# A change to a kernel

A Trainium2 kernel in Tile for eight cores. Each change is traced through the code before it is run; then its result is given, and at the end why.

## The inputs

From the reference program:

~~~python
D_MODEL = 1024
BATCH = 1
SEQ = 512
DEPTH = 1
N_META = 16
N_HEADS = 16
N_KV_HEADS = 4
HEAD_DIM = 64
Q_GROUP = N_HEADS // N_KV_HEADS
WINDOW = 128
BLOCK = 128
SSM_WIDTH = D_MODEL // 2
SSM_GROUP_CH = 16
SSM_GROUPS = SSM_WIDTH // SSM_GROUP_CH
SSM_STATE = 64
N_DIR = 2
DT_MIN = 1e-3
DT_MAX = 1e-1
D_FF = 2816
EPS = 1e-6
NEG = -1e30
ATTN_Q = N_HEADS * HEAD_DIM
ATTN_KV = N_KV_HEADS * HEAD_DIM
SPLITS = [ATTN_Q, ATTN_Q + ATTN_KV, ATTN_Q + 2 * ATTN_KV,
          ATTN_Q + 2 * ATTN_KV + SSM_WIDTH,
          ATTN_Q + 2 * ATTN_KV + SSM_WIDTH + D_MODEL]
IN_COLS = ATTN_Q + 2 * ATTN_KV + SSM_WIDTH + 2 * D_MODEL
kernel_name = "hybrid_s5_swa_macaron_encoder"
~~~

The reference program's inputs, by name, type and shape, before any split over the cores:

~~~text
x: bfloat16 [1, 512, 1024]
meta_tokens: bfloat16 [16, 1024]
ffn1_norm: bfloat16 [1, 1024]
ffn1_w_gate: bfloat16 [1, 1024, 2816]
ffn1_w_up: bfloat16 [1, 1024, 2816]
ffn1_w_down: bfloat16 [1, 2816, 1024]
mix_norm: bfloat16 [1, 1024]
w_in: bfloat16 [1, 1024, 4096]
ssm_lam_re: bfloat16 [1, 2, 32, 64]
ssm_lam_im: bfloat16 [1, 2, 32, 64]
ssm_log_dt: bfloat16 [1, 2, 32]
ssm_b_re: bfloat16 [1, 2, 32, 64, 16]
ssm_b_im: bfloat16 [1, 2, 32, 64, 16]
ssm_c_re: bfloat16 [1, 2, 32, 16, 64]
ssm_c_im: bfloat16 [1, 2, 32, 16, 64]
ssm_d: bfloat16 [1, 512]
ssm_w_glu: bfloat16 [1, 512, 512]
attn_sink: bfloat16 [1, 16]
w_branch_ssm: bfloat16 [1, 512, 1024]
w_branch_attn: bfloat16 [1, 1024, 1024]
w_out: bfloat16 [1, 1024, 1024]
ffn2_norm: bfloat16 [1, 1024]
ffn2_w_gate: bfloat16 [1, 1024, 2816]
ffn2_w_up: bfloat16 [1, 1024, 2816]
ffn2_w_down: bfloat16 [1, 2816, 1024]
final_norm: bfloat16 [1024]
~~~

## The kernel

This version passes the check below. Parts that the changes do not touch are left out, as marked.

~~~python
import numpy as np
from concourse import mybir
import concourse.bass as bass
AF = mybir.ActivationFunctionType
ALU = mybir.AluOpType
BF = mybir.dt.bfloat16
F32 = mybir.dt.float32
G = [list(range(8))]
ALLC = ("core_a", "core_b", "hbm")
FF = 352
FT = [(0, 128), (128, 128), (256, 96)]
EPS = 1e-6
def input_shard_spec():
    s = {}
    for n in ("ffn1", "ffn2"):
        s[n + "_w_gate"] = (None, None, ALLC)
        s[n + "_w_up"] = (None, None, ALLC)
        s[n + "_w_down"] = (None, ALLC, None)
    for n in ("ssm_lam_re", "ssm_lam_im", "ssm_log_dt", "ssm_b_re", "ssm_b_im", "ssm_c_re", "ssm_c_im"):
        s[n] = (None, None, ALLC)
    s["ssm_d"] = (None, ALLC)
    s["attn_sink"] = (None, ALLC)
    return s
def _tables():
# ... lines 25 to 39 left out
    q = np.arange(128)[:, None]
    def variant(rs):
        cols = []
        for r in rs:
            rel = r * 64 + np.arange(64) - 128
            d = np.abs(q - rel[None, :]).astype(np.float32)
            cols.append(np.where(d <= 128, d, np.float32(1e30)))
        return np.concatenate(cols + [np.zeros((128, 17), np.float32)], 1)
# ... lines 48 to 50 left out
def kernel(tc, ins, outs):
    nc = tc.nc
    out = outs[0]
    V, S, P, T, SP = nc.vector, nc.scalar, nc.gpsimd, nc.tensor, nc.sync
    ctab, ftab, dtab, stab = _tables()
    with tc.sbuf_pool(name="sb", bufs=1) as pool, tc.psum_pool(name="ps", bufs=1) as pp:
        cur = [pool]
        work = [None]
        def phase(nm):
            if work[0] is not None:
                work[0].__exit__(None, None, None)
            work[0] = None
            if nm:
                work[0] = tc.sbuf_pool(name=nm, bufs=1, reuse_waits="tile")
                cur[0] = work[0].__enter__()
        phase("ph1")
        def sb(shape, dt, name, tag=None):
            return pool.tile(shape, dt, name=name, tag=tag or name)
        def sw(shape, dt, name, tag=None, bufs=1):
            return cur[0].tile(shape, dt, name=name, tag=tag or name, bufs=bufs)
        def psA(name, shape=(128, 512), dt=F32):
            return pp.tile(list(shape), dt, name=name, tag="A", bufs=4)
        def psB(name, shape=(128, 512), dt=F32):
            return pp.tile(list(shape), dt, name=name, tag="B", bufs=2)
        def psC(name, shape=(128, 512), dt=F32):
            return pp.tile(list(shape), dt, name=name, tag="C", bufs=2)
        pid = SP.partition_id()
        x = ins["x"][0]
        meta = ins["meta_tokens"]
        xt = {}
        def load_x(hf):
            for rh in range(2):
                t = sw([128, 1024], BF, f"xt{hf}{rh}")
                xt[hf, rh] = t
                for r in range(4):
                    row = 64 * (4 * rh + r) + 32 * hf
                    (SP if r % 2 == 0 else S).dma_start(out=t[32 * r:32 * r + 32, :], in_=x[row:row + 32, :])
        const_b = nc.inline_tensor(ctab, name="ctab")
        const_f = nc.inline_tensor(ftab, name="ftab")
        const_d = nc.inline_tensor(dtab, name="dtab")
        const_s = nc.inline_tensor(stab, name="stab")
        load_x(0)
        xm = sw([16, 1024], BF, "xm")
        mv = meta.rearrange("(r h) c -> h r c", h=2)
        for hf in range(2):
            S.dma_start(out=xm[8 * hf:8 * hf + 8, :], in_=mv[hf])
        cb = sb([128, 276], BF, "cb")
        S.dma_start(out=cb[:], in_=const_b[:, :])
        ident = cb[:, 0:128]
        halfi = cb[:, 128:256]
        g1 = sb([128, 8], BF, "g1")
        S.dma_start(out=g1[:], in_=ins["ffn1_norm"][0].rearrange("(k p) -> p k", p=128))
        w = {}
        def load_ffn(n):
            wg = sb([128, 8, FF], BF, n + "g", tag="wgate")
            wu = sb([128, 8, FF], BF, n + "u", tag="wup")
            wd = sb([128, 3, 1024], BF, n + "d", tag="wdown")
            w[n] = (wg, wu, wd)
            gsrc = ins[n + "_w_gate"][0].rearrange("(k p) n -> p k n", p=128)
            usrc = ins[n + "_w_up"][0].rearrange("(k p) n -> p k n", p=128)
            for k in range(0, 8, 2):
                SP.dma_start(out=wg[:, k:k + 2, :], in_=gsrc[:, k:k + 2, :])
            for k in range(0, 8, 2):
                SP.dma_start(out=wu[:, k:k + 2, :], in_=usrc[:, k:k + 2, :])
        def load_down(n):
            wd = w[n][2]
            for i, (o, m) in enumerate(FT):
                for c in range(2):
                    SP.dma_start(out=wd[0:m, i, 512 * c:512 * c + 512], in_=ins[n + "_w_down"][0, o:o + m, 512 * c:512 * c + 512])
        load_ffn("ffn1")
        load_x(1)
        load_down("ffn1")
        xo = []
        for hf in range(2):
            t = sw([33, 1024], BF, f"xo{hf}")
            SP.dma_start(out=t[0:32, :], in_=x[bass.ds(pid * 64 + 32 * hf, 32), :])
            SP.dma_start(out=t[32:33, :], in_=meta[bass.ds(pid * 2 + hf, 1), :])
            xo.append(t)
        rawC = sw([128, 128], BF, "rawC")
        rawL = sw([8, 128], BF, "rawL")
        dtb = sw([128, 4], BF, "dtb")
        Bt = sw([128, 2, 4, 16], BF, "Bt")
        for ri, (cn, bn, ln) in enumerate((("ssm_c_re", "ssm_b_re", "ssm_lam_re"), ("ssm_c_im", "ssm_b_im", "ssm_lam_im"))):
            for d in range(2):
                SP.dma_start(out=rawC[64 * ri:64 * ri + 64, 64 * d:64 * d + 64], in_=ins[cn][0, d].rearrange("g c p -> (g c) p"))
                SP.dma_start(out=Bt[64 * d:64 * d + 64, ri, :, :], in_=ins[bn][0, d].rearrange("g p c -> p g c"))
                SP.dma_start(out=rawL[4 * ri:4 * ri + 4, 64 * d:64 * d + 64], in_=ins[ln][0, d])
        for d in range(2):
            SP.dma_start(out=dtb[64 * d:64 * d + 64, :], in_=ins["ssm_log_dt"][0, d].partition_broadcast(64))
        dcol = sb([32, 2], BF, "dcol")
        SP.dma_start(out=dcol[:], in_=ins["ssm_d"][0].rearrange("(a q) -> q a", q=32))
        cf = sb([128, 130], F32, "cf")
        SP.dma_start(out=cf[:], in_=const_f[:, :])
        g2 = sb([128, 8], BF, "g2")
        SP.dma_start(out=g2[:], in_=ins["mix_norm"][0].rearrange("(k p) -> p k", p=128))
        g3 = sb([128, 8], BF, "g3")
        SP.dma_start(out=g3[:], in_=ins["ffn2_norm"][0].rearrange("(k p) -> p k", p=128))
# ... lines 148 to 151 left out
        SP.dma_start(out=slope[:], in_=const_s[0, bass.ds(pid * 2, 2)].partition_broadcast(128))
        sink = sb([128, 2], BF, "sink")
        SP.dma_start(out=sink[:], in_=ins["attn_sink"][0].partition_broadcast(128))
        win = ins["w_in"][0].rearrange("(k p) n -> p k n", p=128)
        wk = sb([128, 8, 128], BF, "wkv")
        SP.dma_start(out=wk[:, :, 0:64], in_=win[:, :, bass.ds((pid // 2) * 64 + 1024, 64)])
        SP.dma_start(out=wk[:, :, 64:128], in_=win[:, :, bass.ds((pid // 2) * 64 + 1280, 64)])
        wuu = sb([128, 8, 64], BF, "wuu")
        SP.dma_start(out=wuu[:], in_=win[:, :, bass.ds(pid * 64 + 1536, 64)])
        wq = sb([128, 8, 128], BF, "wq")
        SP.dma_start(out=wq[:], in_=win[:, :, bass.ds(pid * 128, 128)])
# ... lines 163 to 168 left out
        for k in range(4):
            SP.dma_start(out=wglu[:, k, :], in_=src[:, k, :])
        def load_sq(nm, kk):
            t = (sw if nm == "w_out" else sb)([128, kk, 1024], BF, nm)
            s_ = ins[nm][0].rearrange("(k p) n -> p k n", p=128)
            for k in range(kk):
                for c in range(2):
                    SP.dma_start(out=t[:, k, 512 * c:512 * c + 512], in_=s_[:, k, 512 * c:512 * c + 512])
            return t
# ... lines 178 to 181 left out
        mhalf = sb([128, 64], F32, "mhalf")
        P.memset(mhalf[:], -0.5)
        cnt = [0]
        def copy(o, i):
            cnt[0] += 1
            if cnt[0] % 2:
                S.copy(o, i)
            else:
                V.tensor_copy(o, i)
        HX = sw([128, 2, 8, 8, 33], BF, "HX", tag="HX")
        def norm_rows(t, n, nm, use_act):
            xn = sw([128, 1024], BF, "xn" + nm, tag="xn", bufs=2)
            ss = sb([128, 1], F32, "ss" + nm)
            if use_act:
                S.activation(out=xn[0:n, :], in_=t[0:n, :], func=AF.Square, accum_out=ss[0:n, :])
            else:
                V.scalar_tensor_tensor(out=xn[0:n, :], in0=t[0:n, :], scalar=1.0, in1=t[0:n, :], op0=ALU.mult, op1=ALU.mult, accum_out=ss[0:n, :])
            ms = sb([128, 1], F32, "ms" + nm)
            V.tensor_scalar(out=ms[0:n, :], in0=ss[0:n, :], scalar1=1.0 / 1024, scalar2=EPS, op0=ALU.mult, op1=ALU.add)
            rs = sb([128, 1], F32, "rs" + nm)
            P.tensor_tensor(out=rs[0:n, :], in0=ms[0:n, :], in1=mhalf[0:n, 0:1], op=ALU.pow)
            V.tensor_scalar(out=xn[0:n, :], in0=t[0:n, :], scalar1=rs[0:n, 0:1], scalar2=None, op0=ALU.mult)
            return xn
        def x_tile(hf, rh, use_act):
            xn = norm_rows(xt[hf, rh], 128, f"{hf}{rh}", use_act)
            pt = psA(f"pt{hf}{rh}", (128, 8, 128), BF)
            for k in range(8):
                T.transpose(out=pt[:, k, :], in_=xn[:, 128 * k:128 * k + 128], identity=ident)
            for k2 in range(2):
                V.tensor_tensor(out=HX[:, hf, 4 * k2:4 * k2 + 4, 4 * rh:4 * rh + 4, 0:32],
                                in0=pt[:, 4 * k2:4 * k2 + 4, :].rearrange("p k (r l) -> p k r l", l=32),
                                in1=g1[:, 4 * k2:4 * k2 + 4].unsqueeze(2).unsqueeze(3).broadcast_to([128, 4, 4, 32]), op=ALU.mult)
        def meta_tile():
            xn = norm_rows(xm, 16, "m", True)
            pt = psA("ptm", (128, 8, 16), BF)
            for k in range(8):
                T.transpose(out=pt[:, k, :], in_=xn[0:16, 128 * k:128 * k + 128], identity=ident[0:16, 0:16])
            for hf in range(2):
                V.tensor_tensor(out=HX[:, hf, :, :, 32], in0=pt[:, :, 8 * hf:8 * hf + 8],
                                in1=g1[:].unsqueeze(2).broadcast_to([128, 8, 8]), op=ALU.mult)
        x_tile(0, 0, True)
        x_tile(0, 1, False)
        meta_tile()
        def gate_up(n, hf, rhs, N):
            wg, wu, _ = w[n]
            acts = []
            for i, (o, m) in enumerate(FT):
                pg = psA(f"pg{n}{hf}{i}")
                for k in range(8):
                    T.matmul(pg[0:m, 0:N], lhsT=wg[:, k, o:o + m], rhs=rhs(k), start=(k == 0), stop=(k == 7))
                sg = pool.tile([128, 264], BF, name=f"sg{n}{hf}{i}", tag="sg", bufs=3)
                S.activation(out=sg[0:m, 0:N], in_=pg[0:m, 0:N], func=AF.Silu)
                pu = psA(f"pu{n}{hf}{i}")
                for k in range(8):
                    T.matmul(pu[0:m, 0:N], lhsT=wu[:, k, o:o + m], rhs=rhs(k), start=(k == 0), stop=(k == 7))
                a = pool.tile([128, 264], BF, name=f"act{n}{hf}{i}", tag="act", bufs=6)
                V.tensor_tensor(out=a[0:m, 0:N], in0=pu[0:m, 0:N], in1=sg[0:m, 0:N], op=ALU.mult)
                acts.append(a)
            return acts
        def ffn1_half(hf):
            acts = gate_up("ffn1", hf, lambda k: HX[:, hf, k, :, :].rearrange("p r l -> p (r l)"), 264)
            wd = w["ffn1"][2]
            part = sw([128, 8, 8, 33], BF, f"part{hf}", tag=f"part{hf}")
            for c in range(8):
                pd = psB(f"pd{hf}{c}")
                for i, (o, m) in enumerate(FT):
                    T.matmul(pd[:, 0:264], lhsT=wd[0:m, i, 128 * c:128 * c + 128], rhs=acts[i][0:m, 0:264], start=(i == 0), stop=(i == 2))
                copy(part[:, :, c, :], pd[:, 0:264].rearrange("p (s l) -> p s l", l=33))
            recv = sw([128, 8, 264], BF, f"recv{hf}", tag=f"recv{hf}")
            with tc.collective(replica_groups=G, shared_outs=[recv[:]], sems=1) as cc:
                inc = cc.remote_dma_broadcast_einops(recv[:], part[:].rearrange("p s c l -> p s (c l)"), remote_sem=cc.sems[0], rearrange="R p S f -> S p R f")
                cc.wait_inc(cc.sems[0], inc, acquire=[recv[:]])
            return recv
        h1T = sb([128, 2, 8, 33], F32, "h1T")
        hnO = sb([128, 2, 8, 33], BF, "hnO")
        HN = []
        def rms_T(hps, L, gcol, dst, nm):
            sq = pool.tile([128, 8, 64], BF, name="sq" + nm, tag="sq", bufs=2)
# ... lines 260 to 263 left out
            ms = pool.tile([128, 64], F32, name="msT" + nm, tag="msT", bufs=2)
            V.tensor_scalar(out=ms[:, 0:L], in0=pss[:, 0:L], scalar1=1.0 / 1024, scalar2=EPS, op0=ALU.mult, op1=ALU.add)
            rs = pool.tile([128, 64], F32, name="rsT" + nm, tag="rsT", bufs=2)
            P.tensor_tensor(out=rs[:, 0:L], in0=ms[:, 0:L], in1=mhalf[:, 0:L], op=ALU.pow)
            hg = pool.tile([128, 8, 64], F32, name="hg" + nm, tag="hg", bufs=2)
            V.tensor_tensor(out=hg[:, :, 0:L], in0=hps, in1=gcol[:].unsqueeze(2).broadcast_to([128, 8, L]), op=ALU.mult)
            V.tensor_tensor(out=dst, in0=hg[:, :, 0:L], in1=rs[:, 0:L].unsqueeze(1).broadcast_to([128, 8, L]), op=ALU.mult)
        def mid_half(hf, recv):
            ph = psC(f"ph{hf}")
            for c in range(8):
                T.matmul(ph[:, 33 * c:33 * c + 33], lhsT=xo[hf][0:33, 128 * c:128 * c + 128], rhs=ident[0:33, 0:33], start=(c == 0), stop=False)
            for r in range(8):
                T.matmul(ph[:, 0:264], lhsT=halfi, rhs=recv[:, r, :], start=False, stop=(r == 7))
            hv = ph[:, 0:264].rearrange("p (c l) -> p c l", l=33)
            rms_T(hv, 33, g2, hnO[:, hf, :, :], f"m{hf}")
            S.copy(h1T[:, hf, :, :], hv)
            with tc.collective(replica_groups=G, shared_outs=[HN[hf][:]], sems=1) as cc:
                inc = cc.remote_dma_broadcast_einops(HN[hf][:].rearrange("p r c l -> p r (c l)"), hnO[:, hf, :, :].rearrange("p c l -> p (c l)"), remote_sem=cc.sems[0], repeat="R p f -> S p R f")
                cc.wait_inc(cc.sems[0], inc, acquire=[HN[hf][:]])
        KT = sb([128, 8, 64], BF, "KT")
        VT = sb([128, 8, 64], BF, "VT")
        VMt = sb([128, 16], BF, "VMt")
        KM = sb([128, 17], BF, "KM")
        P.memset(KM[:, 16:17], 0.0)
        QT = sb([128, 8, 64], BF, "QT")
        Um = sb([128, 2, 2, 4, 33], BF, "Um")
        def proj_u(hf):
            pu = psA(f"pU{hf}")
            for gp in range(2):
                for k in range(8):
                    for s4 in range(4):
                        T.matmul(pu[32 * s4:32 * s4 + 32, 64 * gp:64 * gp + 64], lhsT=wuu[:, k, 32 * gp:32 * gp + 32],
                                 rhs=HN[hf][:, :, k, s4:32:4], start=(k == 0), stop=(k == 7), tile_position=(0, 32 * s4))
            for gp in range(2):
                for k in range(8):
                    for e in range(2):
                        s4 = 2 * e + hf
                        T.matmul(pu[32 * s4:32 * s4 + 32, 128 + 4 * gp:132 + 4 * gp], lhsT=wuu[:, k, 32 * gp:32 * gp + 32],
                                 rhs=HN[hf][:, e::2, k, 32], start=(k == 0), stop=(k == 7), tile_position=(0, 32 * s4))
            for m in range(2):
                for e in range(2):
                    s4 = 2 * e + hf
                    pr = slice(32 * s4, 32 * s4 + 32)
                    V.tensor_scalar(out=Um[pr, m, :, :, 0], in0=pu[pr, 128:136].rearrange("p (g a) -> p g a", g=2),
                                    scalar1=maskf[pr, m:m + 1], scalar2=None, op0=ALU.mult)
                for gp in range(2):
                    o = Um[:, m, gp, :, 1:33].rearrange("p a (R h q) -> p R h q a", h=2, q=2)[:, :, hf]
                    i_ = pu[:, 64 * gp:64 * gp + 64].rearrange("p (R q a) -> p R q a", q=2, a=4)
                    if m == 0:
                        V.tensor_scalar(out=o, in0=i_, scalar1=maskf[:, m:m + 1], scalar2=None, op0=ALU.mult)
                    else:
                        S.activation(out=o, in_=i_, func=AF.Copy, scale=maskf[:, m:m + 1])
        def proj_kv(hf):
            pk = psA(f"pK{hf}")
            for k in range(8):
                T.matmul(pk[:, 0:264], lhsT=wk[:, k, :], rhs=HN[hf][:, :, k, :], start=(k == 0), stop=(k == 7))
            kx = pk[0:64, 0:264].rearrange("p (r l) -> p r l", l=33)
            vx = pk[64:128, 0:264].rearrange("p (r l) -> p r l", l=33)
            hs = slice(32 * hf, 32 * hf + 32)
            S.copy(KT[0:64, :, hs], kx[:, :, 0:32])
            V.tensor_copy(KT[64:128, :, hs], kx[:, :, 0:32])
            V.tensor_copy(VT[64:128, :, hs], vx[:, :, 0:32])
            S.copy(KM[0:64, 8 * hf:8 * hf + 8], kx[:, :, 32])
            V.tensor_copy(KM[64:128, 8 * hf:8 * hf + 8], kx[:, :, 32])
            V.tensor_copy(VMt[64:128, 8 * hf:8 * hf + 8], vx[:, :, 32])
        def proj_q(hf):
            pq = psA(f"pQ{hf}")
            for k in range(8):
                T.matmul(pq[:, 0:256], lhsT=wq[:, k, :], rhs=HN[hf][:, :, k, 0:32], start=(k == 0), stop=(k == 7))
            S.activation(out=QT[:, :, 32 * hf:32 * hf + 32], in_=pq[:, 0:256].rearrange("p (r l) -> p r l", l=32), func=AF.Copy, scale=-0.125)
        maskf = sb([128, 2], F32, "maskf")
        V.tensor_copy(maskf[:], cb[:, 256:258])
        CX = sb([128, 2, 4, 256], BF, "CX")
        TT = sb([128, 2, 448], BF, "TT")
        BL = sb([128, 2, 2, 4, 128], BF, "BL")
        Ej = sb([128, 2, 33, 4], F32, "Ej")
        Pj = sb([128, 2, 33, 4], F32, "Pj")
        R16 = sb([128, 2, 4, 33], F32, "R16")
        W = sb([128, 264], F32, "W")
        def ssm_setup():
            ptc = psC("ptc", (128, 128), BF)
            T.transpose(out=ptc[:], in_=rawC[:], identity=ident)
            CT = sw([128, 2, 4, 16], F32, "CT")
            V.tensor_copy(CT[:].rearrange("p a b c -> p (a b c)"), ptc[:])
            ptl = psC("ptl", (128, 8), BF)
            T.transpose(out=ptl[:], in_=rawL[0:8, :], identity=ident[0:8, 0:8])
            lam = sw([128, 2, 4], F32, "lam")
            V.tensor_copy(lam[:].rearrange("p a b -> p (a b)"), ptl[:])
            n4 = [0]
            def t4(nm=None):
                n4[0] += 1
                return sw([128, 4], F32, f"q4_{n4[0]}")
            def tt(a, b, op):
                o = t4()
                V.tensor_tensor(out=o[:], in0=a, in1=b, op=op)
                return o[:]
            def ts(a, s1, op0, s2=None, op1=None):
                o = t4()
                if op1 is None:
                    V.tensor_scalar(out=o[:], in0=a, scalar1=s1, scalar2=None, op0=op0)
                else:
                    V.tensor_scalar(out=o[:], in0=a, scalar1=s1, scalar2=s2, op0=op0, op1=op1)
                return o[:]
            def act(a, f, scale=1.0):
                o = t4()
                S.activation(out=o[:], in_=a, func=f, scale=scale)
                return o[:]
# ... lines 371 to 374 left out
            ea = act(a, AF.Exp)
            r16 = act(a, AF.Exp, 16.0)
            tah = act(a, AF.Tanh, 0.5)
            n = ts(th, float(1.0 / (2 * np.pi)), ALU.mult)
            n = ts(n, 12582912.0, ALU.add)
            n = ts(n, -12582912.0, ALU.add)
            c1 = 6.28125
            c2 = float(2 * np.pi - 6.28125)
# ... lines 383 to 395 left out
            LP = sw([128, 2, 17, 4], F32, "LP")
# ... lines 397 to 407 left out
            BB = sw([128, 2, 4, 16], F32, "BB")
            u1 = sw([128, 2, 4, 16], F32, "u1")
            u2 = sw([128, 2, 4, 16], F32, "u2")
            def b16(v):
                return v.unsqueeze(2).broadcast_to([128, 4, 16])
            for ri in range(2):
                V.tensor_tensor(out=u1[:, ri], in0=Bt[:, ri], in1=b16(fr), op=ALU.mult)
                V.tensor_tensor(out=u2[:, ri], in0=Bt[:, ri], in1=b16(fi), op=ALU.mult)
            V.tensor_tensor(out=BB[:, 0], in0=u1[:, 0], in1=u2[:, 1], op=ALU.subtract)
            V.tensor_tensor(out=BB[:, 1], in0=u1[:, 1], in1=u2[:, 0], op=ALU.add)
            Bz = sw([128, 2, 4, 32], BF, "Bz")
            P.memset(Bz[:], 0.0)
            for g in range(4):
                o = 16 * (g % 2)
                V.tensor_copy(Bz[:, 0, g, o:o + 16], BB[:, 0, g, :])
                V.tensor_scalar(out=Bz[:, 1, g, o:o + 16], in0=BB[:, 1, g, :], scalar1=-1.0, scalar2=None, op0=ALU.mult)
            c1t = sw([128, 2, 16, 4], F32, "c1t")
            c2t = sw([128, 2, 16, 4], F32, "c2t")
            def double(tab, m, cntm):
                for tmp, part_ in ((c1t, 0), (c2t, 1)):
                    V.tensor_tensor(out=tmp[:, :, 0:cntm, :].rearrange("p r k g -> p r k g"), in0=tab[:, :, 1:1 + cntm, :],
                                    in1=tab[:, part_, m:m + 1, :].unsqueeze(1).broadcast_to([128, 2, cntm, 4]), op=ALU.mult)
                V.tensor_tensor(out=tab[:, 0, m + 1:m + 1 + cntm, :], in0=c1t[:, 0, 0:cntm, :], in1=c2t[:, 1, 0:cntm, :], op=ALU.subtract)
                V.tensor_tensor(out=tab[:, 1, m + 1:m + 1 + cntm, :], in0=c1t[:, 1, 0:cntm, :], in1=c2t[:, 0, 0:cntm, :], op=ALU.add)
            for m in (1, 2, 4, 8):
                double(LP, m, m)
            LPr = sw([128, 2, 17, 4], F32, "LPr")
            for ri in range(2):
                V.tensor_copy(LPr[:, ri, :, :], LP[:, ri, ::-1, :])
            er, ei = cs, sn
            for _ in range(4):
                nr = tt(tt(er, er, ALU.mult), tt(ei, ei, ALU.mult), ALU.subtract)
                ei = ts(tt(er, ei, ALU.mult), 2.0, ALU.mult)
                er = nr
# ... lines 442 to 452 left out
            V.memset(R16[0:64, :, :, 0], 0.0)
            V.memset(R16[64:128, :, :, 32], 0.0)
            V.memset(W[:], 0.0)
            CL = sw([128, 2, 4, 17 * 16], BF, "CL")
            v1 = sb([128, 4, 17, 16], F32, "v1", tag="HN0")
            v2 = sb([128, 4, 17, 16], F32, "v2", tag="HN1")
            LPo = sw([128, 2, 17, 4], F32, "LPo")
            V.tensor_copy(LPo[0:64], LP[0:64])
            V.tensor_copy(LPo[64:128], LPr[64:128])
            def bc(v):
                return v.unsqueeze(2).broadcast_to([128, 4, 17, 16])
            def bl(v):
                return v.rearrange("p k g -> p g k").unsqueeze(3).broadcast_to([128, 4, 17, 16])
            for ri in range(2):
                V.tensor_tensor(out=v1[:], in0=bc(CT[:, ri]), in1=bl(LPo[:, 0]), op=ALU.mult)
                V.tensor_tensor(out=v2[:], in0=bc(CT[:, 1 - ri]), in1=bl(LPo[:, 1]), op=ALU.mult)
                V.tensor_tensor(out=CL[:, ri].rearrange("p g (k c) -> p g k c", c=16), in0=v1[:], in1=v2[:], op=ALU.subtract if ri == 0 else ALU.add)
            CLT = sw([128, 2, 4, 31 * 16], BF, "CLT")
            P.memset(CLT[:], 0.0)
            for ri in range(2):
                V.tensor_copy(CLT[0:64, ri, :, 240:496], CL[0:64, ri, :, 0:256])
                V.tensor_copy(CLT[64:128, ri, :, 0:256], CL[64:128, ri, :, 16:272])
                sgn = 1.0 if ri == 0 else -1.0
                V.tensor_scalar(out=CX[0:64, ri], in0=CL[0:64, ri, :, 16:272], scalar1=sgn, scalar2=None, op0=ALU.mult)
                V.tensor_scalar(out=CX[64:128, ri], in0=CL[64:128, ri, :, 0:256], scalar1=sgn, scalar2=None, op0=ALU.mult)
            Dm = sw([128, 2, 496], BF, "Dm")
            P.memset(Dm[:], 0.0)
            dcf = sw([32, 2], F32, "dcf")
            V.tensor_copy(dcf[:], dcol[:])
            for gp in range(2):
                V.tensor_scalar(out=Dm[0:32, gp, 240:256], in0=cb[0:32, 260:276], scalar1=dcf[:, gp:gp + 1], scalar2=None, op0=ALU.mult)
            for gp in range(2):
                pT = psB(f"pT{gp}")
                for idx in range(5):
                    for s4 in range(4):
                        o = (3 - s4) * 16
                        if idx < 4:
                            e, ri = idx // 2, idx % 2
                            l, r = Bz[:, ri, 2 * gp + e, :], CLT[:, ri, 2 * gp + e, o:o + 448]
                        else:
                            l, r = ident[:, 0:32], Dm[:, gp, o:o + 448]
                        T.matmul(pT[32 * s4:32 * s4 + 32, 0:448], lhsT=l, rhs=r, start=(idx == 0), stop=(idx == 4), tile_position=(0, 32 * s4))
                copy(TT[:, gp, :], pT[:, 0:448])
            LBB = sw([128, 2, 2, 4, 128], BF, "LBB")
            LBo = sw([128, 2, 16, 4], F32, "LBo")
            V.tensor_copy(LBo[0:64], LPr[0:64, :, 1:17, :])
            V.tensor_copy(LBo[64:128], LP[64:128, :, 0:16, :])
            for gp in range(2):
                for ri in range(2):
                    y1 = v1[:, 0:2, 0:16, :].rearrange("p e s c -> p s e c")
                    y2 = v2[:, 0:2, 0:16, :].rearrange("p e s c -> p s e c")
                    def bb(v):
                        return v[:, 2 * gp:2 * gp + 2, :].unsqueeze(1).broadcast_to([128, 16, 2, 16])
                    def lb(v):
                        return v[:, :, 2 * gp:2 * gp + 2].unsqueeze(3).broadcast_to([128, 16, 2, 16])
                    V.tensor_tensor(out=y1, in0=bb(BB[:, ri]), in1=lb(LBo[:, 0]), op=ALU.mult)
                    V.tensor_tensor(out=y2, in0=bb(BB[:, 1 - ri]), in1=lb(LBo[:, 1]), op=ALU.mult)
                    V.tensor_tensor(out=LBB[:, ri, gp].rearrange("p a (s e c) -> p (a s) e c", e=2, c=16), in0=y1, in1=y2, op=ALU.subtract if ri == 0 else ALU.add)
            for ri in range(2):
                pl = psC(f"pl{ri}", (128, 8, 128), BF)
                for i in range(8):
                    T.transpose(out=pl[:, i, :], in_=LBB[:, ri, i // 4, i % 4, :], identity=ident)
                copy(BL[:, ri].rearrange("p a b c -> p (a b) c"), pl[:])
        VAR = [(0, 401, 6), (401, 273, 4), (674, 273, 4)]
        def bias_setup():
            dist = sw([128, 947], BF, "dist")
            S.dma_start(out=dist[:], in_=const_d[:, :])
            sf = sb([128, 2], F32, "sf")
            V.tensor_scalar(out=sf[:], in0=sink[:], scalar1=-1.0, scalar2=None, op0=ALU.mult)
            for h in range(2):
                V.tensor_scalar(out=bias[:, h, :], in0=dist[:], scalar1=slope[:, h:h + 1], scalar2=None, op0=ALU.mult)
                for o, n, _ in VAR:
                    V.tensor_copy(bias[:, h, o + n - 1:o + n], sf[:, h:h + 1])
        def v_setup():
            pv = psA("pv", (128, 5, 64), BF)
            for b in range(4):
                T.transpose(out=pv[:, b, :], in_=VT[64:128, 2 * b:2 * b + 2, :].rearrange("p r l -> p (r l)"), identity=ident[64:128, 64:128])
            T.transpose(out=pv[0:16, 4, :], in_=VMt[64:128, :], identity=ident[64:128, 64:128])
            V.tensor_copy(Vk[:], pv[:, 0:4, :])
            V.tensor_copy(Vm[:], pv[0:16, 4, :])
        def attn_block(b):
# ... lines 534 to 538 left out
            for h in range(2):
# ... lines 540 to 544 left out
                s = cur[0].tile([128, 401], F32, name=f"s{b}{h}", tag="s", bufs=3)
                mn = cur[0].tile([128, 1], F32, name=f"mn{b}{h}", tag="mn", bufs=3)
                V.tensor_tensor_reduce(out=s[:, 0:n], in0=ps[:, 0:n], in1=bias[:, h, o:o + n], scale=1.0, scalar=3.0e38, op0=ALU.add, op1=ALU.min, accum_out=mn[:])
                p = cur[0].tile([128, 401], BF, name=f"p{b}{h}", tag="p", bufs=3)
                sm = cur[0].tile([128, 1], F32, name=f"sm{b}{h}", tag="sm", bufs=3)
                S.activation(out=p[:, 0:n], in_=s[:, 0:n], func=AF.Exp, scale=-1.0, bias=mn[:], accum_out=sm[:])
                rc = cur[0].tile([128, 1], F32, name=f"rc{b}{h}", tag="rc", bufs=3)
                V.reciprocal(out=rc[:], in_=sm[:])
                pn = cur[0].tile([128, 400], BF, name=f"pn{b}{h}", tag="pn", bufs=3)
# ... lines 554 to 558 left out
                pT = cur[0].tile([128, 4, 128], BF, name=f"pT{b}{h}", tag="pTs", bufs=4)
# ... lines 560 to 570 left out
        def ssm_main():
# ... lines 572 to 577 left out
            def tab(t, i):
                return t[:, i].rearrange("p j g -> p g j")
# ... lines 580 to 597 left out
            for gp in range(2):
                py = psA(f"pyS{gp}")
                for e in range(2):
                    o = py[0:32, 256 * e:256 * e + 256]
                    for a in range(4):
                        T.matmul(o, lhsT=Um[:, e, gp, a, 1:33], rhs=TT[:, gp, (12 - 4 * a) * 16:(12 - 4 * a) * 16 + 256], start=(a == 0), stop=False)
                    for ri in range(2):
                        T.matmul(o, lhsT=X[:, ri, 2 * gp + e, 1:33], rhs=CX[:, ri, 2 * gp + e, :], start=False, stop=(ri == 1))
                for e in range(2):
                    S.activation(out=z[:, :, 2 * gp + e, :], in_=py[0:32, 256 * e:256 * e + 256].rearrange("p (t c) -> p t c", c=16), func=AF.Gelu_apprx_tanh)
            zz = sw([64, 512], BF, "zz")
            with tc.collective(replica_groups=G, shared_outs=[zz[:]], sems=1) as cc:
# ... lines 610 to 614 left out
        def gates():
            for dst, off, nm in ((tgs, 0, "s"), (tga, 1024, "a")):
                pg = psB("pgt" + nm)
                for c in range(8):
                    for k in range(8):
                        T.matmul(pg[:, 64 * c:64 * c + 64], lhsT=wgt[:, k, off + 128 * c:off + 128 * c + 128], rhs=hnO[:, :, k, 0:32], start=(k == 0), stop=(k == 7))
                S.activation(out=dst[:].rearrange("p c l -> p (c l)"), in_=pg[:], func=AF.Tanh, scale=0.5)
        ssm_setup()
        r0 = ffn1_half(0)
        x_tile(1, 0, True)
        x_tile(1, 1, False)
        HN += [sb([128, 8, 8, 33], BF, f"HN{hf}") for hf in range(2)]
        mid_half(0, r0)
        r1 = ffn1_half(1)
        proj_u(0)
        proj_kv(0)
        proj_q(0)
        mid_half(1, r1)
        phase("ph2")
        bias = sw([128, 2, 947], F32, "bias")
        Vk = sw([128, 4, 64], BF, "Vk")
        Vm = sw([16, 64], BF, "Vm")
        yT = sw([128, 512], BF, "yT")
        X = sw([128, 2, 4, 33], BF, "X")
        z = sw([32, 16, 4, 16], BF, "z")
        bias_setup()
        wout = load_sq("w_out", 8)
        load_ffn("ffn2")
        load_down("ffn2")
        gates()
        proj_u(1)
# ... lines 646 to 665 left out
        S.activation(out=tgl[:], in_=pgl[:, 0:256], func=AF.Tanh, scale=0.5)
        ys = sw([128, 4, 64], BF, "ys")
        V.scalar_tensor_tensor(out=ys[:].rearrange("p c l -> p (c l)"), in0=tgl[:], scalar=1.0, in1=zT[:].rearrange("p c l -> p (c l)"), op0=ALU.add, op1=ALU.mult)
# ... lines 669 to 673 left out
        V.scalar_tensor_tensor(out=mA[:], in0=tgs[:].rearrange("p c l -> p (c l)"), scalar=1.0, in1=p1[:], op0=ALU.add, op1=ALU.mult)
# ... lines 675 to 679 left out
        V.scalar_tensor_tensor(out=mB[:], in0=tga[:].rearrange("p c l -> p (c l)"), scalar=1.0, in1=p2[:], op0=ALU.add, op1=ALU.mult)
        mg = sw([128, 8, 64], BF, "mg")
        V.scalar_tensor_tensor(out=mg[:].rearrange("p c l -> p (c l)"), in0=mA[:], scalar=0.5, in1=mB[:], op0=ALU.mult, op1=ALU.add)
# ... lines 683 to 687 left out
        for hf in range(2):
# ... lines 689 to 691 left out
        for hf in range(2):
            rms_T(h2T[:, :, 32 * hf:32 * hf + 32], 32, g3, hn2[:, hf, :, :], f"f{hf}")
        for hf in range(2):
# ... lines 695 to 702 left out
        V.tensor_tensor(out=h2l[:], in0=h2T[:], in1=h2h[:], op=ALU.subtract)
# ... lines 704 to 718 left out
        def final_half(hf, rd):
# ... lines 720 to 729 left out
            sqf = pool.tile([128, 256], BF, name=f"sqf{hf}", tag="sqf")
# ... lines 731 to 755 left out
~~~

## The check

Each version is built for the chip and then run in the instruction-level simulator with its race detector on. The run must end, and the outputs must be finite and agree with the reference within bounds. A version can fail by a data race, a semaphore race, a deadlock, NaN or inf, wrong values, a read of memory that it has not written, or a refusal by the build. The simulator fills memory that was never written with NaN and refuses most reads of bytes that still belong to an earlier tile. Tile gives a tile its slot at its first write; tiles of one tag take their slots in the order in which the code first writes them, while other ready work may be reordered; a deadlock over slots is found when the kernel is built.

## Change 1, to the kernel above

~~~diff
--- before.py
+++ after.py
@@ -78,13 +78,12 @@
         x = ins["x"][0]
         meta = ins["meta_tokens"]
         xt = {}
+        xv = x.rearrange("(r h l) c -> h r l c", h=2, l=32)
         def load_x(hf):
             for rh in range(2):
                 t = sw([128, 1024], BF, f"xt{hf}{rh}")
                 xt[hf, rh] = t
-                for r in range(4):
-                    row = 64 * (4 * rh + r) + 32 * hf
-                    (SP if r % 2 == 0 else S).dma_start(out=t[32 * r:32 * r + 32, :], in_=x[row:row + 32, :])
+                (SP if rh == 0 else S).dma_start(out=t[:], in_=xv[hf, 4 * rh:4 * rh + 4])
         const_b = nc.inline_tensor(ctab, name="ctab")
         const_f = nc.inline_tensor(ftab, name="ftab")
         const_d = nc.inline_tensor(dtab, name="dtab")
@@ -92,8 +91,7 @@
         load_x(0)
         xm = sw([16, 1024], BF, "xm")
         mv = meta.rearrange("(r h) c -> h r c", h=2)
-        for hf in range(2):
-            S.dma_start(out=xm[8 * hf:8 * hf + 8, :], in_=mv[hf])
+        S.dma_start(out=xm[:], in_=mv)
         cb = sb([128, 276], BF, "cb")
         S.dma_start(out=cb[:], in_=const_b[:, :])
         ident = cb[:, 0:128]
@@ -101,23 +99,34 @@
         g1 = sb([128, 8], BF, "g1")
         S.dma_start(out=g1[:], in_=ins["ffn1_norm"][0].rearrange("(k p) -> p k", p=128))
         w = {}
-        def load_ffn(n):
+        def load_ffn(n, step):
             wg = sb([128, 8, FF], BF, n + "g", tag="wgate")
             wu = sb([128, 8, FF], BF, n + "u", tag="wup")
             wd = sb([128, 3, 1024], BF, n + "d", tag="wdown")
             w[n] = (wg, wu, wd)
             gsrc = ins[n + "_w_gate"][0].rearrange("(k p) n -> p k n", p=128)
             usrc = ins[n + "_w_up"][0].rearrange("(k p) n -> p k n", p=128)
-            for k in range(0, 8, 2):
-                SP.dma_start(out=wg[:, k:k + 2, :], in_=gsrc[:, k:k + 2, :])
-            for k in range(0, 8, 2):
-                SP.dma_start(out=wu[:, k:k + 2, :], in_=usrc[:, k:k + 2, :])
+            for k in range(0, 8, step):
+                SP.dma_start(out=wg[:, k:k + step, :], in_=gsrc[:, k:k + step, :])
+            for k in range(0, 8, step):
+                SP.dma_start(out=wu[:, k:k + step, :], in_=usrc[:, k:k + step, :])
         def load_down(n):
             wd = w[n][2]
             for i, (o, m) in enumerate(FT):
-                for c in range(2):
-                    SP.dma_start(out=wd[0:m, i, 512 * c:512 * c + 512], in_=ins[n + "_w_down"][0, o:o + m, 512 * c:512 * c + 512])
-        load_ffn("ffn1")
+                SP.dma_start(out=wd[0:m, i, :], in_=ins[n + "_w_down"][0, o:o + m, :])
+        load_ffn("ffn1", 4)
+        rawC = sw([128, 2, 64], BF, "rawC")
+        rawL = sw([8, 2, 64], BF, "rawL")
+        dtb = sw([128, 4], BF, "dtb")
+        Bt = sw([128, 2, 4, 16], BF, "Bt")
+        for ri, ln in enumerate(("ssm_lam_re", "ssm_lam_im")):
+            S.dma_start(out=rawL[4 * ri:4 * ri + 4], in_=ins[ln][0].rearrange("d g p -> g d p"))
+        for d in range(2):
+            S.dma_start(out=dtb[64 * d:64 * d + 64, :], in_=ins["ssm_log_dt"][0, d].partition_broadcast(64))
+        for ri, (cn, bn) in enumerate((("ssm_c_re", "ssm_b_re"), ("ssm_c_im", "ssm_b_im"))):
+            S.dma_start(out=rawC[64 * ri:64 * ri + 64], in_=ins[cn][0].rearrange("d g c p -> (g c) d p"))
+            for d in range(2):
+                S.dma_start(out=Bt[64 * d:64 * d + 64, ri], in_=ins[bn][0, d].rearrange("g p c -> p g c"))
         load_x(1)
         load_down("ffn1")
         xo = []
@@ -126,17 +135,6 @@
             SP.dma_start(out=t[0:32, :], in_=x[bass.ds(pid * 64 + 32 * hf, 32), :])
             SP.dma_start(out=t[32:33, :], in_=meta[bass.ds(pid * 2 + hf, 1), :])
             xo.append(t)
-        rawC = sw([128, 128], BF, "rawC")
-        rawL = sw([8, 128], BF, "rawL")
-        dtb = sw([128, 4], BF, "dtb")
-        Bt = sw([128, 2, 4, 16], BF, "Bt")
-        for ri, (cn, bn, ln) in enumerate((("ssm_c_re", "ssm_b_re", "ssm_lam_re"), ("ssm_c_im", "ssm_b_im", "ssm_lam_im"))):
-            for d in range(2):
-                SP.dma_start(out=rawC[64 * ri:64 * ri + 64, 64 * d:64 * d + 64], in_=ins[cn][0, d].rearrange("g c p -> (g c) p"))
-                SP.dma_start(out=Bt[64 * d:64 * d + 64, ri, :, :], in_=ins[bn][0, d].rearrange("g p c -> p g c"))
-                SP.dma_start(out=rawL[4 * ri:4 * ri + 4, 64 * d:64 * d + 64], in_=ins[ln][0, d])
-        for d in range(2):
-            SP.dma_start(out=dtb[64 * d:64 * d + 64, :], in_=ins["ssm_log_dt"][0, d].partition_broadcast(64))
         dcol = sb([32, 2], BF, "dcol")
         SP.dma_start(out=dcol[:], in_=ins["ssm_d"][0].rearrange("(a q) -> q a", q=32))
         cf = sb([128, 130], F32, "cf")
@@ -188,6 +186,18 @@
                 S.copy(o, i)
             else:
                 V.tensor_copy(o, i)
+        I32 = mybir.dt.int32
+        def rsqrt(dst, v, shape, nm):
+            y = pool.tile(shape, F32, name="ry" + nm, tag="ry", bufs=2)
+            u = pool.tile(shape, F32, name="ru" + nm, tag="ru", bufs=2)
+            yv = y[:, 0:v.shape[1]]
+            uv = u[:, 0:v.shape[1]]
+            V.tensor_scalar(out=yv.bitcast(I32), in0=v.bitcast(I32), scalar1=1, scalar2=None, op0=ALU.logical_shift_right)
+            V.tensor_scalar(out=yv.bitcast(I32), in0=yv.bitcast(I32), scalar1=-1, scalar2=0x5F3759DF, op0=ALU.mult, op1=ALU.add)
+            for i in range(3):
+                V.tensor_tensor(out=uv, in0=yv, in1=yv, op=ALU.mult)
+                V.scalar_tensor_tensor(out=uv, in0=uv, scalar=-0.5, in1=v, op0=ALU.mult, op1=ALU.mult)
+                V.scalar_tensor_tensor(out=dst if i == 2 else yv, in0=uv, scalar=1.5, in1=yv, op0=ALU.add, op1=ALU.mult)
         HX = sw([128, 2, 8, 8, 33], BF, "HX", tag="HX")
         def norm_rows(t, n, nm, use_act):
             xn = sw([128, 1024], BF, "xn" + nm, tag="xn", bufs=2)
@@ -219,9 +229,6 @@
             for hf in range(2):
                 V.tensor_tensor(out=HX[:, hf, :, :, 32], in0=pt[:, :, 8 * hf:8 * hf + 8],
                                 in1=g1[:].unsqueeze(2).broadcast_to([128, 8, 8]), op=ALU.mult)
-        x_tile(0, 0, True)
-        x_tile(0, 1, False)
-        meta_tile()
         def gate_up(n, hf, rhs, N):
             wg, wu, _ = w[n]
             acts = []
@@ -264,7 +271,7 @@
             ms = pool.tile([128, 64], F32, name="msT" + nm, tag="msT", bufs=2)
             V.tensor_scalar(out=ms[:, 0:L], in0=pss[:, 0:L], scalar1=1.0 / 1024, scalar2=EPS, op0=ALU.mult, op1=ALU.add)
             rs = pool.tile([128, 64], F32, name="rsT" + nm, tag="rsT", bufs=2)
-            P.tensor_tensor(out=rs[:, 0:L], in0=ms[:, 0:L], in1=mhalf[:, 0:L], op=ALU.pow)
+            rsqrt(rs[:, 0:L], ms[:, 0:L], [128, 64], nm)
             hg = pool.tile([128, 8, 64], F32, name="hg" + nm, tag="hg", bufs=2)
             V.tensor_tensor(out=hg[:, :, 0:L], in0=hps, in1=gcol[:].unsqueeze(2).broadcast_to([128, 8, L]), op=ALU.mult)
             V.tensor_tensor(out=dst, in0=hg[:, :, 0:L], in1=rs[:, 0:L].unsqueeze(1).broadcast_to([128, 8, L]), op=ALU.mult)
@@ -333,7 +340,7 @@
             S.activation(out=QT[:, :, 32 * hf:32 * hf + 32], in_=pq[:, 0:256].rearrange("p (r l) -> p r l", l=32), func=AF.Copy, scale=-0.125)
         maskf = sb([128, 2], F32, "maskf")
         V.tensor_copy(maskf[:], cb[:, 256:258])
-        CX = sb([128, 2, 4, 256], BF, "CX")
+        CL = sb([128, 2, 4, 288], BF, "CL")
         TT = sb([128, 2, 448], BF, "TT")
         BL = sb([128, 2, 2, 4, 128], BF, "BL")
         Ej = sb([128, 2, 33, 4], F32, "Ej")
@@ -342,11 +349,11 @@
         W = sb([128, 264], F32, "W")
         def ssm_setup():
             ptc = psC("ptc", (128, 128), BF)
-            T.transpose(out=ptc[:], in_=rawC[:], identity=ident)
+            T.transpose(out=ptc[:], in_=rawC[:].rearrange('p a b -> p (a b)'), identity=ident)
             CT = sw([128, 2, 4, 16], F32, "CT")
             V.tensor_copy(CT[:].rearrange("p a b c -> p (a b c)"), ptc[:])
             ptl = psC("ptl", (128, 8), BF)
-            T.transpose(out=ptl[:], in_=rawL[0:8, :], identity=ident[0:8, 0:8])
+            T.transpose(out=ptl[:], in_=rawL[0:8].rearrange('p a b -> p (a b)'), identity=ident[0:8, 0:8])
             lam = sw([128, 2, 4], F32, "lam")
             V.tensor_copy(lam[:].rearrange("p a b -> p (a b)"), ptl[:])
             n4 = [0]
@@ -375,6 +382,7 @@
             ea = act(a, AF.Exp)
             r16 = act(a, AF.Exp, 16.0)
             tah = act(a, AF.Tanh, 0.5)
+            yield
             n = ts(th, float(1.0 / (2 * np.pi)), ALU.mult)
             n = ts(n, 12582912.0, ALU.add)
             n = ts(n, -12582912.0, ALU.add)
@@ -420,7 +428,7 @@
             for g in range(4):
                 o = 16 * (g % 2)
                 V.tensor_copy(Bz[:, 0, g, o:o + 16], BB[:, 0, g, :])
-                V.tensor_scalar(out=Bz[:, 1, g, o:o + 16], in0=BB[:, 1, g, :], scalar1=-1.0, scalar2=None, op0=ALU.mult)
+                V.tensor_copy(Bz[:, 1, g, o:o + 16], BB[:, 1, g, :])
             c1t = sw([128, 2, 16, 4], F32, "c1t")
             c2t = sw([128, 2, 16, 4], F32, "c2t")
             def double(tab, m, cntm):
@@ -431,9 +439,6 @@
                 V.tensor_tensor(out=tab[:, 1, m + 1:m + 1 + cntm, :], in0=c1t[:, 1, 0:cntm, :], in1=c2t[:, 0, 0:cntm, :], op=ALU.add)
             for m in (1, 2, 4, 8):
                 double(LP, m, m)
-            LPr = sw([128, 2, 17, 4], F32, "LPr")
-            for ri in range(2):
-                V.tensor_copy(LPr[:, ri, :, :], LP[:, ri, ::-1, :])
             er, ei = cs, sn
             for _ in range(4):
                 nr = tt(tt(er, er, ALU.mult), tt(ei, ei, ALU.mult), ALU.subtract)
@@ -453,28 +458,24 @@
             V.memset(R16[0:64, :, :, 0], 0.0)
             V.memset(R16[64:128, :, :, 32], 0.0)
             V.memset(W[:], 0.0)
-            CL = sw([128, 2, 4, 17 * 16], BF, "CL")
-            v1 = sb([128, 4, 17, 16], F32, "v1", tag="HN0")
-            v2 = sb([128, 4, 17, 16], F32, "v2", tag="HN1")
-            LPo = sw([128, 2, 17, 4], F32, "LPo")
-            V.tensor_copy(LPo[0:64], LP[0:64])
-            V.tensor_copy(LPo[64:128], LPr[64:128])
+            v1 = sb([128, 4, 18, 16], F32, "v1", tag="HN0")
+            v2 = sb([128, 4, 18, 16], F32, "v2", tag="HN1")
+            LPo = sw([128, 2, 18, 4], F32, "LPo")
+            P.memset(LPo[:], 0.0)
+            for ri in range(2):
+                P.tensor_copy(LPo[0:64, ri, 0:17], LP[0:64, ri])
+                P.tensor_copy(LPo[64:128, ri, 1:18], LP[64:128, ri, ::-1, :])
             def bc(v):
-                return v.unsqueeze(2).broadcast_to([128, 4, 17, 16])
+                return v.unsqueeze(2).broadcast_to([128, 2, 18, 16])
             def bl(v):
-                return v.rearrange("p k g -> p g k").unsqueeze(3).broadcast_to([128, 4, 17, 16])
-            for ri in range(2):
-                V.tensor_tensor(out=v1[:], in0=bc(CT[:, ri]), in1=bl(LPo[:, 0]), op=ALU.mult)
-                V.tensor_tensor(out=v2[:], in0=bc(CT[:, 1 - ri]), in1=bl(LPo[:, 1]), op=ALU.mult)
-                V.tensor_tensor(out=CL[:, ri].rearrange("p g (k c) -> p g k c", c=16), in0=v1[:], in1=v2[:], op=ALU.subtract if ri == 0 else ALU.add)
-            CLT = sw([128, 2, 4, 31 * 16], BF, "CLT")
-            P.memset(CLT[:], 0.0)
-            for ri in range(2):
-                V.tensor_copy(CLT[0:64, ri, :, 240:496], CL[0:64, ri, :, 0:256])
-                V.tensor_copy(CLT[64:128, ri, :, 0:256], CL[64:128, ri, :, 16:272])
-                sgn = 1.0 if ri == 0 else -1.0
-                V.tensor_scalar(out=CX[0:64, ri], in0=CL[0:64, ri, :, 16:272], scalar1=sgn, scalar2=None, op0=ALU.mult)
-                V.tensor_scalar(out=CX[64:128, ri], in0=CL[64:128, ri, :, 0:256], scalar1=sgn, scalar2=None, op0=ALU.mult)
+                return v.rearrange("p k g -> p g k").unsqueeze(3).broadcast_to([128, 2, 18, 16])
+            for ri in range(2):
+                for h in range(2):
+                    hs = slice(2 * h, 2 * h + 2)
+                    V.tensor_tensor(out=v1[:, hs], in0=bc(CT[:, ri, hs]), in1=bl(LPo[:, 0, :, hs]), op=ALU.mult)
+                    V.tensor_tensor(out=v2[:, hs], in0=bc(CT[:, 1 - ri, hs]), in1=bl(LPo[:, 1, :, hs]), op=ALU.mult)
+                    V.scalar_tensor_tensor(out=CL[:, ri, hs].rearrange("p g k -> p (g k)"), in0=v1[:, hs].rearrange("p g k c -> p (g k c)"), scalar=1.0 if ri == 0 else -1.0,
+                                           in1=v2[:, hs].rearrange("p g k c -> p (g k c)"), op0=ALU.mult, op1=ALU.subtract)
             Dm = sw([128, 2, 496], BF, "Dm")
             P.memset(Dm[:], 0.0)
             dcf = sw([32, 2], F32, "dcf")
@@ -483,31 +484,34 @@
                 V.tensor_scalar(out=Dm[0:32, gp, 240:256], in0=cb[0:32, 260:276], scalar1=dcf[:, gp:gp + 1], scalar2=None, op0=ALU.mult)
             for gp in range(2):
                 pT = psB(f"pT{gp}")
-                for idx in range(5):
-                    for s4 in range(4):
-                        o = (3 - s4) * 16
-                        if idx < 4:
-                            e, ri = idx // 2, idx % 2
-                            l, r = Bz[:, ri, 2 * gp + e, :], CLT[:, ri, 2 * gp + e, o:o + 448]
-                        else:
-                            l, r = ident[:, 0:32], Dm[:, gp, o:o + 448]
-                        T.matmul(pT[32 * s4:32 * s4 + 32, 0:448], lhsT=l, rhs=r, start=(idx == 0), stop=(idx == 4), tile_position=(0, 32 * s4))
+                for s4 in range(4):
+                    o = (3 - s4) * 16
+                    po_ = pT[32 * s4:32 * s4 + 32, :]
+                    T.matmul(po_[:, 0:448], lhsT=ident[:, 0:32], rhs=Dm[:, gp, o:o + 448], start=True, stop=False, tile_position=(0, 32 * s4))
+                    for idx in range(4):
+                        e, ri = idx // 2, idx % 2
+                        g = 2 * gp + e
+                        T.matmul(po_[:, 0:256 - o], lhsT=Bz[64:128, ri, g, :], rhs=CL[64:128, ri, g, 32 + o:288], start=False, stop=False, tile_position=(64, 32 * s4))
+                        T.matmul(po_[:, 240 - o:448], lhsT=Bz[0:64, ri, g, :], rhs=CL[0:64, ri, g, 0:208 + o], start=False, stop=(idx == 3), tile_position=(0, 32 * s4))
                 copy(TT[:, gp, :], pT[:, 0:448])
             LBB = sw([128, 2, 2, 4, 128], BF, "LBB")
             LBo = sw([128, 2, 16, 4], F32, "LBo")
-            V.tensor_copy(LBo[0:64], LPr[0:64, :, 1:17, :])
-            V.tensor_copy(LBo[64:128], LP[64:128, :, 0:16, :])
+            for ri in range(2):
+                P.tensor_copy(LBo[0:64, ri], LP[0:64, ri, 15::-1, :])
+            P.tensor_copy(LBo[64:128], LP[64:128, :, 0:16, :])
+            yy = sw([128, 2, 16, 2, 16], F32, "yy")
             for gp in range(2):
                 for ri in range(2):
-                    y1 = v1[:, 0:2, 0:16, :].rearrange("p e s c -> p s e c")
-                    y2 = v2[:, 0:2, 0:16, :].rearrange("p e s c -> p s e c")
+                    y1 = v1[:, 0:2, 0:16, :].rearrange("p e s c -> p s e c") if gp == 0 else yy[:, 0]
+                    y2 = v2[:, 0:2, 0:16, :].rearrange("p e s c -> p s e c") if gp == 0 else yy[:, 1]
+                    E_ = V if gp == 0 else P
                     def bb(v):
                         return v[:, 2 * gp:2 * gp + 2, :].unsqueeze(1).broadcast_to([128, 16, 2, 16])
                     def lb(v):
                         return v[:, :, 2 * gp:2 * gp + 2].unsqueeze(3).broadcast_to([128, 16, 2, 16])
-                    V.tensor_tensor(out=y1, in0=bb(BB[:, ri]), in1=lb(LBo[:, 0]), op=ALU.mult)
-                    V.tensor_tensor(out=y2, in0=bb(BB[:, 1 - ri]), in1=lb(LBo[:, 1]), op=ALU.mult)
-                    V.tensor_tensor(out=LBB[:, ri, gp].rearrange("p a (s e c) -> p (a s) e c", e=2, c=16), in0=y1, in1=y2, op=ALU.subtract if ri == 0 else ALU.add)
+                    E_.tensor_tensor(out=y1, in0=bb(BB[:, ri]), in1=lb(LBo[:, 0]), op=ALU.mult)
+                    E_.tensor_tensor(out=y2, in0=bb(BB[:, 1 - ri]), in1=lb(LBo[:, 1]), op=ALU.mult)
+                    E_.tensor_tensor(out=LBB[:, ri, gp].rearrange("p a (s e c) -> p (a s) e c", e=2, c=16), in0=y1, in1=y2, op=ALU.subtract if ri == 0 else ALU.add)
             for ri in range(2):
                 pl = psC(f"pl{ri}", (128, 8, 128), BF)
                 for i in range(8):
@@ -602,7 +606,7 @@
                     for a in range(4):
                         T.matmul(o, lhsT=Um[:, e, gp, a, 1:33], rhs=TT[:, gp, (12 - 4 * a) * 16:(12 - 4 * a) * 16 + 256], start=(a == 0), stop=False)
                     for ri in range(2):
-                        T.matmul(o, lhsT=X[:, ri, 2 * gp + e, 1:33], rhs=CX[:, ri, 2 * gp + e, :], start=False, stop=(ri == 1))
+                        T.matmul(o, lhsT=X[:, ri, 2 * gp + e, 1:33], rhs=CL[:, ri, 2 * gp + e, 16:272], start=False, stop=(ri == 1))
                 for e in range(2):
                     S.activation(out=z[:, :, 2 * gp + e, :], in_=py[0:32, 256 * e:256 * e + 256].rearrange("p (t c) -> p t c", c=16), func=AF.Gelu_apprx_tanh)
             zz = sw([64, 512], BF, "zz")
@@ -619,17 +623,23 @@
                     for k in range(8):
                         T.matmul(pg[:, 64 * c:64 * c + 64], lhsT=wgt[:, k, off + 128 * c:off + 128 * c + 128], rhs=hnO[:, :, k, 0:32], start=(k == 0), stop=(k == 7))
                 S.activation(out=dst[:].rearrange("p c l -> p (c l)"), in_=pg[:], func=AF.Tanh, scale=0.5)
-        ssm_setup()
+        setup = ssm_setup()
+        next(setup)
+        x_tile(0, 0, True)
+        x_tile(0, 1, False)
+        meta_tile()
         r0 = ffn1_half(0)
         x_tile(1, 0, True)
         x_tile(1, 1, False)
         HN += [sb([128, 8, 8, 33], BF, f"HN{hf}") for hf in range(2)]
         mid_half(0, r0)
         r1 = ffn1_half(1)
+        mid_half(1, r1)
         proj_u(0)
         proj_kv(0)
         proj_q(0)
-        mid_half(1, r1)
+        for _ in setup:
+            pass
         phase("ph2")
         bias = sw([128, 2, 947], F32, "bias")
         Vk = sw([128, 4, 64], BF, "Vk")
@@ -639,7 +649,7 @@
         z = sw([32, 16, 4, 16], BF, "z")
         bias_setup()
         wout = load_sq("w_out", 8)
-        load_ffn("ffn2")
+        load_ffn("ffn2", 2)
         load_down("ffn2")
         gates()
         proj_u(1)
~~~

### Trace

1. Hunks in diff order.
 - `load_x`: four 32-row DMAs become one DMA per `xt` tile, through `xv`; `xm` becomes one DMA.
 - `load_ffn(n, step)`: pieces of `step` k-rows; `load_down` writes whole 1024-column rows.
 - `rawC`, `rawL`, `dtb`, `Bt` loads move earlier onto the S queue, with 3-D `rawC`/`rawL`.
 - `rsqrt`: new tags `ry`, `ru` (bufs 2); replaces the GpSimd `pow` in `rms_T`.
 - First `x_tile`/`meta_tile` calls move after `next(setup)`.
 - `CX` is dropped; `CL` [128,2,4,288] is now persistent.
 - `ssm_setup` becomes a generator with `yield`; its remainder runs after `proj_q(0)`.
 - `Bz` loses its sign; `LPr` and `CLT` go; `v1`/`v2` grow to 18 in tags HN0/HN1; `LPo` has 18 entries.
 - The `pT` matmuls are split into two partition halves, tile rows 64 and 0.
 - `LBo` copies move to GpSimd, and `yy` serves gp=1.
 - `ssm_main` reads `CL[..., 16:272]`; `mid_half(1)` moves before `proj_u(0)`.

2. Loads. The old row was `64*(4*rh+r)+32*hf`, plus l. `xv` splits row = 64r+32h+l, so `xv[hf, 4*rh:4*rh+4]` walks r, then l: for hf=1, rh=1 the first row is 288, as before. `mv` is [2,8,1024], giving row 8*hf+r, also as before. The out side is [128,1024] against [4,32,1024], with equal counts and equal order; whether the builder takes differing ranks is not shown. `rawC`: "(g c) d p" gives 64×2×64, the old 64*d column layout. `rawL`: g, d, p gives 4×2×64. All four tiles are written before `next(setup)` runs.

3. `load_ffn("ffn1", 4)` runs k=0,4; `("ffn2", 2)` runs k=0,2,4,6. Both cover 8. `load_down` covers 128, 128 and 96 rows × 1024.

4. `rsqrt`. Shift and arithmetic sit in separate instructions. Does `-1*i + 0x5F3759DF` lose bits? VectorE arithmetic is fp32, so an integer near 2^30 rounds by at most some 64 units out of 2^23 mantissa steps. That changes the first guess by about 1e-5, far less than its own error. Then u=y², u=−0.5·u·v, y=(u+1.5)y, three times; the last goes to `dst`. Widths are L=33 or 32, taken from `v.shape[1]`. The numbers come out right.

5. `LPo` and `CL`. Rows 0:64 hold LP[k] for k=0..16, with k=17 zero. Rows 64:128 hold LP[17−k] for k=1..17, with k=0 zero; the memset fills what is left. Old `CX` lower half: k=1..16; the new `CL[16:272]` is the same. Old upper half: LP[16−j], j=0..15; new k=j+1 gives LP[16−j]. Sign for ri=1: (v1·−1)−v2 = −(v1+v2), the old `sgn`; with `Bz` now positive the product is unchanged. The values hold.

6. `pT` columns. At s4=0, o=48: the upper half had `CLT` columns 48..255, so 208 output columns; new `0:256-o` = 208 and `CL[32+48:288]` = 208. The lower half had j ≥ 240−48 = 192; new `240-o:448` = 256 columns and `CL[0:256]` = 256. At s4=3, o=0: 256 from `CL[32:288]`, 208 from `CL[0:208]`. The dropped terms were zeros. start=True comes once, on the Dm matmul over all 448 columns, so every column's bit is set in that quadrant before the halves add.

7. Are the two halves safe in the array? For s4=0, idx=0 the neighbours are:
 `T.matmul(po_[:, 0:256 - o], lhsT=Bz[64:128, ...], ..., tile_position=(64, 32 * s4))`
 `T.matmul(po_[:, 240 - o:448], lhsT=Bz[0:64, ...], ..., tile_position=(0, 32 * s4))`
 Both contract 64 partitions, the first in array rows 64–127, the second in rows 0–63. Both write `po_`, partitions 0–31 of one `pT` tile, which is one bank (448·4 = 1792 B). Columns 192..207 are written by both, and the rest lies in the same bank × quadrant anyway.

8. Does queue order close that? The TensorE page of the Trainium skill says matmuls in different row groups run concurrently, with starts about 4 ns apart. Its PSUM page says different row tiles cannot access one bank at the same time, that software must synchronise them, and that two such writes into one bank × quadrant raise PSUM_COLLISION. Both instructions are on TensorE, and between them Tile gives queue order only, which is enough except across row tiles. No wait, other engine or separate PSUM tile stands between them. The pattern repeats for idx 0..3, s4 0..3 and gp 0..1: 32 adjacent pairs. The old code had K=128 everywhere here, so only column tiles differed. This is a bank conflict on every schedule that keeps the printed order.

9. Slot order of HN1 and v2. `mid_half(1)` writes HN1 first; the rest of the setup then writes `v2`, tag HN1, one slot. `v2` must wait for HN1's last reader, and `proj_u(1)` is traced later. Is this a cycle? `proj_u(1)` needs HN1, `wuu`, an A-tag bank and `Um`; the printed setup uses only B and C banks. So `proj_u(1)` can run ahead of `v2`. `proj_kv(1)` and `proj_q(1)` lie in lines left out; if A-tag tiles depending on setup come before them, a cycle would form. That cannot be settled from the printed lines. HN0's readers all precede `v1`, so that slot frees.

10. GpSimd operands: `LPo`, `LBo`, `LP`, `BB`, `yy` and `LBB` are all SBUF. `LP[0:64, ri, 15::-1]` gives 16 entries, equal to the old `LPr[1:17]`. Dependent Pool copies get their waits from Tile.

11. Space. Persistent growth: v1/v2 tags 4608−4352 = 256 each, `CL` over `CX` 512, `ry`/`ru` 4·256 = 1024; together 2 KiB. Phase 1 loses `CL` 4352, `CLT` 7936 and `LPr` 544, and gains `yy` 4096. Growth is small, and the total cannot be formed.

12. Weighing. Arithmetic, indices and first writers hold up. Two faults remain: the HN1 slot cycle, which depends on unseen lines, and the row-tile pair into one bank, which the printed code contains on any order. The forecast is a data race in the form of a PSUM bank conflict at the `pT` matmuls; a build-time deadlock is the second possibility.

Verdict before the run: it fails with a data race (chance of passing: 25 in 100).

### Result

The version failed with a data race.

~~~text
concourse.bass_interp.WorkerRaceCondition: Worker process crashed during simulation: 1 (exit code 1), 2 (exit code 1), 3 (exit code 1), 4 (exit code 1), 5 (exit code 1), 6 (exit code 1), 7 (exit code 1), 8 (exit code 1)
Worker 1 raised bass_rust.PsumBankConflict: PSUM bank conflict (core 0): PE WRITE(pT0_1048) and the earlier PE WRITE(pT0_1048) both use PSUM bank 6, partitions 0-31, and nothing orders them: the earlier instruction is PE instruction #922 and engine PE is only synchronized with PE instructions through #920. PSUM collision: two Tensor Engine matmuls from different row tiles (stationary operands at SBUF partitions 64 and 0, tiling mode 64x32) write the same PSUM bank quadrant (partitions 0-31 and 0-31) without ordering. The PE array runs different row tiles of one tiling mode concurrently; on trn [cut]
Prior Instruction I-1050 :  PE Matmult wait:S[DVE_88]>=215 out=[dt.float32@pT0_1048_set:[[512, 32], [1, 208]]] in=[dt.bfloat16@CL_253_set+147536:[[2304, 64], [1, 208]], dt.bfloat16@Bz_922_set+16384:[[256, 64], [1, 32]]] start_tensor_calc=False stop_tensor_calc=False tile_size=(64, 32) tile_position=(64, 0) ldweights=False  layer=timed_kernel
Current Instruction I-1051 :  PE Matmult out=[dt.float32@pT0_1048_set+192:[[512, 32], [1, 256]]] in=[dt.bfloat16@CL_253_set:[[2304, 64], [1, 256]], dt.bfloat16@Bz_922_set:[[256, 64], [1, 32]]] start_tensor_calc=False stop_tensor_calc=False tile_size=(64, 32) tile_position=(0, 0) ldweights=False  layer=timed_kernel
Prior Instruction Traceback:
File "kernel.py", line 641, in kernel
for _ in setup:
File "kernel.py", line 494, in ssm_setup
T.matmul(po_[:, 0:256 - o], lhsT=Bz[64:128, ri, g, :], rhs=CL[64:128, ri, g, 32 + o:288], start=False, stop=False, tile_position=(64, 32 * s4))
~~~

## Trying a fix

Steps 7 and 8 found it: prior I-1050 (`Bz[64:128]`, 208 columns of `pT0`) and current I-1051 (`Bz[0:64]`, 256 columns) share bank 6, partitions 0-31. The repair gives row tile 64 its own bank, summed afterwards. The message is cut after "on trn".

~~~diff
--- before.py
+++ after.py
@@ -485,14 +485,20 @@
             for gp in range(2):
                 pT = psB(f"pT{gp}")
+                pX = psC(f"pX{gp}")
                 for s4 in range(4):
                     o = (3 - s4) * 16
                     po_ = pT[32 * s4:32 * s4 + 32, :]
-                    T.matmul(po_[:, 0:448], lhsT=ident[:, 0:32], rhs=Dm[:, gp, o:o + 448], start=True, stop=False, tile_position=(0, 32 * s4))
+                    px_ = pX[32 * s4:32 * s4 + 32, :]
+                    T.matmul(po_[:, 0:448], lhsT=ident[0:64, 0:32], rhs=Dm[0:64, gp, o:o + 448], start=True, stop=False, tile_position=(0, 32 * s4))
+                    T.matmul(px_[:, 0:256], lhsT=Dm[64:128, gp, 0:32], rhs=Dm[64:128, gp, 0:256], start=True, stop=False, tile_position=(64, 32 * s4))
                     for idx in range(4):
                         e, ri = idx // 2, idx % 2
                         g = 2 * gp + e
-                        T.matmul(po_[:, 0:256 - o], lhsT=Bz[64:128, ri, g, :], rhs=CL[64:128, ri, g, 32 + o:288], start=False, stop=False, tile_position=(64, 32 * s4))
+                        T.matmul(px_[:, 0:256 - o], lhsT=Bz[64:128, ri, g, :], rhs=CL[64:128, ri, g, 32 + o:288], start=False, stop=(idx == 3), tile_position=(64, 32 * s4))
                         T.matmul(po_[:, 240 - o:448], lhsT=Bz[0:64, ri, g, :], rhs=CL[0:64, ri, g, 0:208 + o], start=False, stop=(idx == 3), tile_position=(0, 32 * s4))
-                copy(TT[:, gp, :], pT[:, 0:448])
+                up = v1[:, 2:4].rearrange("p g k c -> p (g k c)")[:, 0:256]
+                V.tensor_copy(up, pX[:, 0:256])
+                V.tensor_tensor(out=TT[:, gp, 0:256], in0=pT[:, 0:256], in1=up, op=ALU.add)
+                copy(TT[:, gp, 256:448], pT[:, 256:448])
             LBB = sw([128, 2, 2, 4, 128], BF, "LBB")
             LBo = sw([128, 2, 16, 4], F32, "LBo")
~~~

Every `pT` write now uses row tile 0 and every `pX` write row tile 64, in separate banks. The zero matmul defines all 256 columns, and the add has one PSUM operand. The staging reuses `v1[:, 2:4]`, 576 floats, apart from `y1`, so SBUF does not grow; tag C gains two short-lived tiles. The simulator was reached, so the HN1 cycle did not stop the build. Left: a value error or later race that the crash hid, perhaps among the GpSimd copies. Chance of passing: 80 in 100.

The patched version passed the check.

The run confirms that the build and simulation complete with values within bounds; it was not run on a chip. The patch cures the fault: each row tile accumulates in a bank of its own. It gives up the single accumulation in `pT`, adding a zero matmul for each `s4` and, per `gp`, a tag C bank, a copy and an add. The narrowing of the `Dm` matmul to 64 rows was not tested alone and is not proven necessary.

## Why change 1 failed

The deciding rule is on the PSUM page of the Trainium skill: TensorE matmuls from different row tiles of one tiling mode may not write one bank × quadrant together, and software must order them. Queue order alone does not. Before the change these lines contracted all 128 partitions, so they differed only in column tile.

A chip would be harmed: the PSUM page measured error 1004 for such writes from four fp32 columns up.

The trace in hindsight. The forecast was right. Steps 7 and 8 decided it, and their 1792 bytes, overlap 192 to 207 and 32 pairs recount correctly.

Step 11 is false in listing only "gains `yy` 4096": `LPo` also grows from 544 to 576 bytes.

Step 9 rested on left-out lines. Its doubt is settled: the failing version was built and reached simulation, so the build found no slot cycle, and the patched version, which passed, keeps that order. Step 12 was therefore wrong to count the cycle as one of two remaining faults. Step 2's doubt about differing ranks is settled by the same build.

To carry over. When TensorE matmuls that read different partition ranges, such as the two halves of a split contraction, write one PSUM bank, check the row part of each tile position: two row tiles of one tiling mode must not write one bank × quadrant unless something beyond queue order separates them.
